# A change to a kernel

A Trainium2 kernel in raw Bass. Each change is traced through the code before it is run; then its result is given, and at the end why.

## The inputs

From the reference program:

~~~python
D_MODEL = 2048
BATCH = 1
SEQ = 256
DEPTH = 1
GLA_HEADS = 4
GLA_DK = (D_MODEL // 2) // GLA_HEADS
GLA_DV = D_MODEL // GLA_HEADS
GLA_GATE_RANK = 16
GLA_GATE_NORMALIZER = 16.0
GLA_CHUNK = 64
MLA_HEADS = 16
MLA_Q_RANK = D_MODEL // 4
MLA_KV_RANK = 512
MLA_NOPE = 128
MLA_ROPE = 64
MLA_V = 128
ROPE_THETA = 10000.0
Q_BLOCK = 128
FFN_HIDDEN = ((8 * D_MODEL // 3 + 255) // 256) * 256
NORM_EPS = 1e-6
N_MOD = 6
IN_WIDTHS = (GLA_HEADS * GLA_DK, GLA_HEADS * GLA_DK, GLA_HEADS * GLA_DV, GLA_HEADS * GLA_DV,
             GLA_GATE_RANK, MLA_Q_RANK, MLA_KV_RANK, MLA_ROPE, D_MODEL, D_MODEL)
IN_TOTAL = sum(IN_WIDTHS)
DEPTH_2 = 2
MEM_LEN = 256
HEAD_DIM = 128
MIX_W = D_MODEL
MEM_HEADS = 4
MEM_W = MEM_HEADS * HEAD_DIM
POOL_W = MIX_W - MEM_W
POOL_WINDOWS = (2, 4, 8, 16)
POOL_GROUPS = len(POOL_WINDOWS)
POOL_GC = POOL_W // POOL_GROUPS
NSA_W = MIX_W - MEM_W
NSA_HEADS = NSA_W // HEAD_DIM
NSA_KV_HEADS = 4
NSA_GROUP = NSA_HEADS // NSA_KV_HEADS
CMP_LEN = 32
def setup_inputs(seed=0):
    out = dict(first_inputs(seed))
    for name, value in second_inputs(seed + 1).items():
        if name != "x":
            out[name + "_2"] = value
    return out
def setup_inputs(seed=0):
    import zlib
    import numpy as np
    out = dict(_drawn_inputs(seed))
    spreads = {}
    factors = {'norm_mix_g': 8.0,
     'gla_onorm_g': 8.0,
     'mla_q_norm_g': 8.0,
     'mla_kv_norm_g': 8.0,
     'norm_ffn_g': 8.0,
     'mem_norm_g_2': 8.0,
     'a_pool_scale_2': 2.737,
     'kv_norm_g_2': 8.0,
     'cmp_pe_2': 4.339}
    for name, (base, spread) in spreads.items():
        noise = np.random.default_rng([zlib.crc32(name.encode()), seed]).standard_normal(out[name].shape)
        drawn = base * np.exp(spread * noise) if base else spread * noise
        out[name] = __import__('jax').numpy.asarray(drawn.astype(out[name].dtype))
    for name, factor in factors.items():
        out[name] = (out[name] * factor).astype(out[name].dtype)
    return out
~~~

## The kernel

This version passes the check below. Parts that the changes do not touch are left out, as marked.

~~~python
import math
from contextlib import ExitStack
import numpy as np
import concourse.bass as bass
from concourse import mybir
F32 = mybir.dt.float32
F32R = mybir.dt.float32r
I32 = mybir.dt.int32
ALU = mybir.AluOpType
ACT = mybir.ActivationFunctionType
AX = mybir.AxisListType
P = 128
S = 256
TT = S // P
D = 2048
DC = D // P
NT = 512
BLK = NT // P
EPS = 1e-6
GLA_H, GLA_DK, GLA_DV, RANK = 4, 256, 512, 16
LEVELS = 7
MLA_H, NOPE, ROPE, QR, KVR = 16, 128, 64, 512, 512
HALF_H = MLA_H // 2
FFN = 5632
FFN_PARTS = (6, 5)
MEM_H, HD = 4, 128
POOL_W, POOL_G, POOL_GC = 1536, 4, 384
NSA_H, NSA_G = 12, 4
CMP_LEN, CMP_STRIDE, CMP_HID = 32, 16, 256
NCMP = (S - CMP_LEN) // CMP_STRIDE + 1
# ... lines 31 to 52 left out
VECTORS = {}
# ... lines 54 to 65 left out
        at, w = CONST[name]
# ... lines 67 to 94 left out
class Product:
    def __init__(self, name, tiles, kp, kc=4, width=NT, split=True, mode="T", dmas=1, rider=0, late=False, across=False, flat=False):
        self.name, self.tiles, self.kp, self.kc, self.width = name, tiles, kp, kc, width
        self.split, self.mode, self.dmas, self.rider = split, mode, dmas, rider
        self.slots = kp + (kp // rider if rider else 0)
        for b in (2, 4):
            if (b * kp) % 4 == 0 and tiles % b == 0:
                break
        self.body, self.turns = (b, tiles // b) if tiles % b == 0 and (b * kp) % 4 == 0 else (tiles, 1)
        if late or flat:
            self.body, self.turns = tiles, 1
        self.order = [(tb, q) for tb in range(self.body) for q in range(kp)]
        if late:
            first = [(tb, q) for tb in range(2) for q in range(kp - 1)] + [(0, kp - 1), (1, kp - 1)]
            self.order = first + self.order[2 * kp:]
        if across:
            self.order = [(tb, q) for q in range(kp) for tb in range(tiles)]
# ... lines 112 to 117 stand in the diff
    return 1024 // STRIPS[s][1]
AHEAD_OF_ALL = [(0, 0)]
AFTER = {"mem_k0": [[(0, 1)], [(0, 2)], [(0, 3)], [(0, 4)]],
         "mem_v0": [[(0, 5)], [(0, 6)], [(0, 7)], [(1, 0), (1, 1)]],
# ... lines 122 to 137 left out
for _h, _n in enumerate(FFN_PARTS):
    PRODUCTS += [Product(f"ffn_in{_h}", 2 * _n, 4, mode="N", flat=True, rider=0 if _h else 4), Product(f"ffn_down{_h}", 4, _n, mode="N")]
PRODUCTS += [Product("pool_u", 3, 4), Product("pool_zu", 3, 4), Product("pool_qm", 1, 4), Product("pool_zm", 1, 4),
# ... lines 141 to 149 stand in the diff
             Product("nsa_zq", 3, 4), Product("nsa_qm", 1, 4), Product("nsa_zm", 1, 4),
             Product("nsa_out", 4, 4, mode="N", late=True)]
LAST_BY_HALVES = {"w_out": 1, "nsa_out": 2}
# ... lines 153 to 156 left out
G = {}
# ... lines 158 to 160 left out
USED = []
# ... lines 162 to 164 left out
def into_ring(kind, dmas, freed=1):
# ... lines 166 to 174 left out
_p = _s = _t = _d = 0
_a = STRIP_TILES
for _at in AHEAD_OF_ALL:
    strip_into_ring(*_at)
# ... lines 179 to 185 stand in the diff
        into_ring("ada" if _ada else "split" if _g.split else "plain", 1 if _ada else _g.dmas)
        for _at in AFTER[_g.name][_k] if _g.name in AFTER else ():
            strip_into_ring(*_at)
# ... lines 189 to 201 stand in the diff
    _g.precut = len(CUT_IN_NORM[_g.name][1]) if _g.name in CUT_IN_NORM else CUT_EARLY.get(_g.name, int(_g.first_ahead))
    G[_g.name] = _g
ADA_TILES = _a
class Norm:
    def __init__(self, name, n, split=True, sums="pairs", turns=False, tmp=False):
        self.name, self.n, self.split, self.sums, self.turns, self.tmp = name, n, split, sums, turns, tmp
# ... lines 208 to 212 left out
N = {}
_a = _c = _k = _m = _pl = _tm = _tu = _di = 0
for _g in NORMS:
    _g.k, _g.a0, _g.m0, _g.c0, _g.plain0, _g.tmp0, _g.turn0, _g.diag0 = _k, _a, _m, _c, _pl, _tm, _tu, _di
# ... lines 217 to 224 left out
    N[_g.name] = _g
# ... lines 226 to 234 left out
for _g in PRODUCTS:
    if _g.name in STEPS:
# ... lines 237 to 239 left out
class Steps:
    def __init__(self, eng, sem):
        self.eng, self.sem, self.n = eng, sem, 0
    def wait(self, ins):
        self.n += 1
        ins.then_inc(self.sem, 1)
        self.eng.wait_ge(self.sem, self.n)
def program(nc, A, out):
    with ExitStack() as ctx:
        def sem(name):
            return ctx.enter_context(nc.semaphore(name))
        base = (nc.sbuf_base + 63) // 64 * 64
        arena = ctx.enter_context(nc.sbuf_tensor("arena", [P, (nc.sbuf_usable_end - base - 64) // 4], F32))
        KB = 1024
        RAW, WHI, WLO, XB, HB, OB, BIG, SMALL = (k * KB for k in (0, 32, 48, 64, 80, 112, 144, 192))
# ... lines 255 to 262 stand in the diff
        o_hi = at("o_hi", OB, [P, DC, S], F32R)
        o_lo = at("o_lo", OB + 16 * KB, [P, DC, S], F32R)
        mem_rows = at("mem_rows", OB + 16 * KB, [P, TT, D])
# ... lines 266 to 330 left out
        kc = at("kc", BIG, [P, NSA_G, S])
        vc = at("vc", BIG + 4 * KB, [P, NSA_G, S])
        ks = at("ks", BIG + 8 * KB, [P, NSA_G, S])
        vs = at("vs", BIG + 12 * KB, [P, TT, NT])
        kw = at("kw", BIG + 16 * KB, [P, NSA_G, S])
# ... lines 336 to 346 stand in the diff
        small = [SMALL]
        def keep(name, shape, dt=F32):
            off = small[0]
# ... lines 350 to 377 left out
        tile_ps = [ctx.enter_context(nc.psum_tensor(f"tile_ps{i}", [P, 1024], F32)) for i in range(2)]
        misc_ps = [ctx.enter_context(nc.psum_tensor(f"misc_ps{i}", [P, 1024], F32)) for i in range(2)]
        bank = [misc_ps[i // 2][:, (i % 2) * 512:(i % 2 + 1) * 512] for i in range(4)]
# ... lines 381 to 384 left out
        def vec(name, i=0, n=1):
            a, _ = VECTORS[name]
            return cols[:, a + i:a + i + n]
        ident, ones = cst("ident"), cst("ones")
# ... lines 389 to 391 left out
        SCRATCH, SOURCE, DEST, GAIN = {}, {}, {}, {}
# ... lines 393 to 414 left out
        landed = [sem(f"landed{i}") for i in range(4)]
        cut_hi = sem("cut_hi")
        cut_lo = sem("cut_lo")
        piece_done = sem("piece_done")
# ... lines 419 to 453 left out
        gl_red, gl_o, gl_out = sem("gl_red"), sem("gl_o"), sem("gl_out")
        la_hi, la_lo, gla_rounded = sem("la_hi"), sem("la_lo"), sem("gla_rounded")
        ld_x_again = sem("ld_x_again")
# ... lines 457 to 463 stand in the diff
            return w.rearrange("(c p) n -> p c n", p=P)
        w_in = rows(A["w_in"][0])
        ada_w, w_out = rows(A["ada_w"][0]), rows(A["w_out"][0])
# ... lines 467 to 476 left out
        def ffn_cols(part):
            first = sum(FFN_PARTS[:part]) * NT
# ... lines 479 to 488 left out
        SRC = {"mem_k0": plain(mem_kv[0], 0), "mem_v0": plain(mem_kv[0], NT),
# ... lines 490 to 506 left out
        for n_, name in enumerate(("nsa_kc", "nsa_vc", "nsa_ks", "nsa_vs", "nsa_kw", "nsa_vw")):
# ... lines 508 to 516 left out
        def turns(eng, g, peel=False):
# ... lines 518 to 523 left out
        def do_next(steps):
            for do in steps:
                if do:
                    do()
                return
# ... lines 529 to 533 left out
        def in_groups(steps, sizes):
            at_ = [sum(sizes[:k]) for k in range(len(sizes))]
# ... lines 536 to 558 left out
        def placed(at_):
            return [at_.get(k) for k in range(max(at_) + 1)]
# ... lines 561 to 573 left out
        def tile_is_done(eng, g, i, tb):
            eng.wait_ge(piece_done, g.p0 + g.done_at[tb] + per(i, g.body * g.kp))
# ... lines 576 to 591 left out
        def strip_sums(s, n):
            base_ = bank[(3, 2, 3)[s]]
            part, b = n // (STRIPS[s][1] // P), n % (STRIPS[s][1] // P)
            at_ = part * DC + STRIPS[s][0] // P + b
            return base_[:, at_:at_ + 1]
        def psum_tile(g, tb):
            return tile_ps[(g.t0 + tb) % 2], taken[(g.t0 + tb) % 2]
        def pair_unit(h, tt, nk, scores, v, apart=1, **rest):
# ... lines 600 to 621 left out
        def nsa_units():
# ... lines 623 to 625 left out
            for h in range(0, NSA_H, 2):
                for tt in range(TT):
# ... lines 628 to 630 left out
                    at_ = slice(tt * NCMP, (tt + 1) * NCMP)
# ... lines 632 to 635 left out
                    for b, (k, v) in enumerate(((ks, vs), (kw, vw))):
                        units.append(pair_unit(
                            h, tt, nk, lambda h: [(nsa_q[:, h, q], k[:, group(h), 0:nk])],
                            lambda h: [v[:, j, gv(h)] for j in range(tt + 1)],
                            add=cst("causal")[:, 2 * P - nk:2 * P], gate=gate(1 + b), first=False, last=b == 1, **rest))
# ... lines 641 to 652 left out
        def _(sp):
            x_in, mem_in = A["x"][0], A["mem_2"][0]
            sp.dma_start(c_row[:], A["c"].rearrange("a (r p) -> (a r) p", p=P)).then_inc(ld_c, 16)
            sp.dma_start(const[:], A["const"]).then_inc(ld_const, 16)
            for tt in range(TT):
                sp.dma_start(mem_rows[:, tt], mem_in[tt * P:(tt + 1) * P]).then_inc(ld_mem[tt], 16)
            def free_slot(g, i, r):
# ... lines 660 to 667 stand in the diff
                    elif now:
                        sp.wait_ge(s_, BEFORE[kind][r - 3])
            def load_ada(g, i, tb, q):
                a, e, r = ada_place(g, tb, q)
                col = bass.ds(per(i, g.ada_tiles(g.body) * NT) + a * NT, NT)
                sp.dma_start(w_raw[r % 4][:].rearrange("p (c n) -> p c n", c=4),
                             ada_w[:, 4 * e:4 * e + 4, col]).then_inc(landed[r % 4], 16)
            def load_strip(s, n):
                r, (c0, w), nc_ = STRIP_RING[s, n], STRIPS[s], strip_chunks(s)
                if r >= 4:
                    free_slot(G["mem_k0"], 0, r)
                dst = w_raw[r % 4][:].rearrange("p (c a n) -> p c a n", c=nc_, a=2)
# ... lines 680 to 685 stand in the diff
                    for e, (tb, q) in enumerate(g.order):
                        free_slot(g, i, ring(g, tb, q))
                        slot = ring(g, tb, q) % 4
                        src = SRC[name](i, tb, g, q)
                        dst = w_raw[slot][:, 0:g.kc * g.width].rearrange("p (c n) -> p c n", c=g.kc)
                        parts = [(dst, src)]
                        if len(src.shape) == 4:
                            dst = dst.rearrange("p c (h e) -> p c h e", h=src.shape[2])
                            parts = [(dst[:, c], src[:, c]) for c in range(g.kc)]
                        elif name == "mla_kr":
                            parts = [(dst[:, :, k * ROPE:(k + 1) * ROPE], src) for k in range(2)]
                        assert len(parts) == g.dmas
                        for d_, s_ in parts:
                            sp.dma_start(d_, s_).then_inc(landed[slot], 16)
# ... lines 700 to 702 left out
                        if name in AFTER:
                            for s, n in AFTER[name][e]:
                                load_strip(s, n)
                            if name == "mem_k0" and e == 3:
                                sp.dma_start(x[:], x_in.rearrange("(t p) d -> p t d", p=P)).then_inc(ld_x, 16)
# ... lines 708 to 713 left out
            sp.wait_ge(piece_done, G["mem_v1"].p1)
            sp.dma_start(gk_w[0:RANK, :], A["gla_gk_w"][0]).then_inc(ld_gk, 16)
            sp.dma_start(gk_w[RANK:RANK + 1, :], A["gla_gk_b"]).then_inc(ld_gk, 16)
            load("gla_k")
            sp.dma_start(gla_const[:].rearrange("p a b c -> p (a b c)"), A["gla_const"]).then_inc(ld_gla, 16)
# ... lines 719 to 721 left out
            for hf in range(2):
                for name in ("mla_qn", "mla_qr", "mla_k", "mla_v"):
                    load(f"{name}{hf}")
            for name in ("mla_wo", "w_out", "ffn_in0", "ffn_down0", "ffn_in1", "ffn_down1",
# ... lines 726 to 733 stand in the diff
                tt, half = k // 2, k % 2
                sp.wait_ge(out_ready[half], tt + 1)
                cs = slice(half * (D // 2), (half + 1) * (D // 2))
                sp.dma_start(out[0, tt * P:(tt + 1) * P, cs], out_rows[:, tt, cs]).then_inc(st_out, 16)
            sp.wait_ge(st_out, 64)
            sp.wait_ge(st_mkv, 64)
        @block.gpsimd
        def _(pool):
            def mem_kv_load(i, after):
                pool.wait_ge(piece_done, G[after].p1)
# ... lines 744 to 754 left out
            def gate_to_row(i, part, mods):
# ... lines 756 to 759 left out
                if i == 0:
                    pool.wait_ge(piece_done, G["mla_wo"].p1)
# ... lines 762 to 767 left out
            pool.wait_ge(piece_done, G["gla_g"].p1)
# ... lines 769 to 771 left out
            pool.wait_ge(sw_turned, sum(FFN_PARTS))
            final_to_part(0)
            final_to_part(1)
            for tb in (2, 3):
                pool.wait_ge(row_gained, tb - 1)
                final_to_part(tb)
# ... lines 778 to 783 stand in the diff
        @block.tensor
        def _(pe):
            def mm(o, l, r, start, stop):
                return nc.tensor.matmul(o, l, r, start=start, stop=stop, skip_group_check=True)
            def product(name, x_hi, x_lo=None, ready=(), chunk_ready=None, between=(), peel=False):
                g, between = G[name], iter(between)
                for s_, v_ in ready:
                    pe.wait_ge(s_, v_)
                for i in turns(pe, g, peel):
                    for e_, (tb, q) in enumerate(g.order):
                        ps, tk = psum_tile(g, tb)
                        use = (g.t0 + tb) // 2
                        if use and q == 0:
                            pe.wait_ge(tk, use + per(i, g.body // 2))
                        if g.split:
                            s_ = g.s0 + e_
                            pe.wait_ge(cut_lo, s_ + 1 + per(i, g.body * g.kp))
                            slots = [w_hi[s_ % 2], w_lo[s_ % 2]]
                            passes = [(0, x_hi), (1, x_hi), (0, x_lo)]
                        else:
                            r = ring(g, tb, q)
                            pe.wait_ge(landed[r % 4], LANDED[r] + per(i, 16 * g.body * g.slots // 4))
                            slots, passes = [w_raw[r % 4]], [(0, x_hi)] + ([(0, x_lo)] if x_lo else [])
# ... lines 807 to 820 left out
                        for c in range(0 if by_halves else g.kc):
                            k = q * g.kc + c
                            begin, end = k == 0, k == g.kp * g.kc - 1
                            if tb == 0 and chunk_ready and (not peel or isinstance(i, int)):
                                for s_, v_ in chunk_ready(k):
                                    pe.wait_ge(s_, v_)
                            for a, (wi, xx) in enumerate(passes):
                                first, final = begin and a == 0, end and a == len(passes) - 1
                                xk = xx(tb, k)
                                if g.mode == "T":
                                    n = xk.shape[-1]
                                    pad = 1 if n == 1 else S
                                    for b in range((g.width + P - 1) // P):
                                        m = min(P, g.width - b * P)
                                        last = mm(ps[0:m, b * pad:b * pad + n], w[wi][:, c, b * P:b * P + m], xk,
                                                  first and (b * pad) % 512 == 0, final)
                                elif g.mode == "N":
# ... lines 838 to 845 stand in the diff
                                                  xk[:, gg * NCMP:(gg + 1) * NCMP], w[wi][:, c, :],
                                                  first and gg == 0, final)
                        last.then_inc(piece_done, 1)
# ... lines 849 to 854 stand in the diff
                pe.wait_ge(ada_done, 4 * (d + 1) + per(i, 4 * n))
                if d:
                    pe.wait_ge(ada_read, d + per(i, n))
# ... lines 858 to 867 left out
            def of(t, c0=0):
                return lambda tb, k: t[:, c0 + k, :]
# ... lines 870 to 916 left out
            def attention_steps(name, values=None):
                us, u0, f0 = UNITS[name], U0[name], FIN0[name]
                n, fins = len(us), [f0]
                def unit_step(s_):
                    if s_ + 1 < n:
                        e_ = s_ + 1
# ... lines 923 to 1103 left out
            for hf in range(2):
# ... lines 1105 to 1107 left out
                turn = rotations(f"mla_q{hf}", cst("rot_mla"), [mla_qr[:, c, :] for c in range(BLK)], f"mla_qr{hf}")
# ... lines 1109 to 1180 left out
                return [(taken[t % 2], t // 2 + 1)] if k % 3 == 0 else []
            product("pool_out", *o, chunk_ready=pooled_or_mem,
                    between=placed({**{k: do for k, do in enumerate([lambda: (mem_a_ready(), mem_a[0]())] + mem_a[1:])},
# ... lines 1184 to 1202 stand in the diff
            product("cmp_k2", of(hidden), ready=[(hid_ready, 1)])
            product("cmp_v2", of(hidden, 2))
            all_taken(pe, G["nsa_gl"])
# ... lines 1206 to 1213 left out
            in_zq, in_qm, in_zm, rest = nsa_woven(attention_steps("nsa"))
# ... lines 1215 to 1229 left out
        def _(act):
            own = Steps(act, act_step)
# ... lines 1232 to 1249 left out
            def cut(g, i, s_, p, r):
                act.wait_ge(landed[r % 4], LANDED[r] + per(i, 16 * g.body * g.slots // 4))
                if s_ >= 2:
                    act.wait_ge(piece_done, SPLIT_AT[s_ + i * g.body * g.kp - 2] + 1)
                for hf in halves(s_):
                    f(w_hi[s_ % 2][:, hf], w_raw[r % 4][:, hf], ACT.Copy).then_inc(cut_hi, 1)
# ... lines 1256 to 1262 left out
            held = []
            def let_go(cuts=None):
                while held and (cuts is None or held[0][0] <= cuts):
                    held.pop(0)[1]()
            def product(name, take=None, between=(), hold=False, later=()):
                g, between = G[name], iter(between)
                if g.split and not g.precut:
                    cut_first(g, 0)
                for i in range(g.turns):
                    for tb in range(g.body):
                        if g.split:
                            first = g.done_at[tb - 1] + 1 if tb else 1
                            for e in range(first, g.done_at[tb] + 1):
                                done = i == 0 and e < g.precut
                                if not done and not (e == g.body * g.kp and i == g.turns - 1 and not g.ahead):
                                    cut(g, i, g.s0 + e, g.p0 + e, ring_of(g, e))
                                let_go(e - first)
                                do_next(between)
                        let_go()
                        if take:
# ... lines 1283 to 1288 stand in the diff
                ps, tk = psum_tile(g, tb)
                tile_is_done(act, g, i, tb)
                take(i, tb, g, ps, tk)
            def copy_to(dst, func=ACT.Copy, scale=1.0, pre=()):
                def take(i, tb, g, ps, tk):
                    for s_, v_ in pre:
                        if tb == 0:
                            act.wait_ge(s_, v_)
                    d = dst(i, tb, g)
                    n = int(np.prod(d.shape[1:]))
                    src = ps[0:d.shape[0], 0:n]
                    if len(d.shape) == 3:
                        src = src.rearrange("p (a b) -> p a b", a=d.shape[1])
                    elif len(d.shape) == 4:
                        src = src.rearrange("p (a b c) -> p a b c", a=d.shape[1], b=d.shape[2])
                    f(d, src, func, scale=scale).then_inc(tk, 1)
                return take
            def chunks(t):
                return lambda i, tb, g: t[:, bass.ds(per(i, g.body * BLK) + tb * BLK, BLK), :]
# ... lines 1308 to 1332 left out
            def apply(name):
                n = N[name]
                cut_in_norm(name, -1)
                if n.split:
                    hi = DEST[name][0]
# ... lines 1338 to 1533 left out
            def latent_rows(name):
                n, dst = N[name], latent[name]
                def take(i, tb, g, ps, tk):
                    for tt in range(TT):
                        act.wait_ge(nm_sq, n.a0 + tt)
                        f(sq_out[:], ps[:, tt * NT:(tt + 1) * NT], ACT.Square, accum_out=row_var[:, tt:tt + 1]).then_inc(nm_sq, 1)
                    act.wait_ge(nm_var, n.k + 1)
                    f(row_rs[:, 0:TT], row_var[:, 0:TT], ACT.Sqrt).then_inc(nm_std, 1)
                    act.wait_ge(lat_root, 1 + (name == "ckv"))
                    act.wait_ge(piece_done, G["gla_wo"].p1)
                    for tt in range(TT):
                        last = f(dst[:, tt, :], ps[:, tt * NT:(tt + 1) * NT], ACT.Copy, scale=row_rs[:, tt:tt + 1])
                    last.then_inc(tk, 1)
                return take
            def latent_high(name):
                act.wait_ge(lat_turned, 1 + (name == "ckv"))
                hi = DEST[name][0]
# ... lines 1551 to 1566 left out
            def merged_high(tb):
                act.wait_ge(wo_turned, tb + 1)
                f(h_hi[:, BLK * tb:BLK * tb + BLK, :], misc_ps[0][:].rearrange("p (a b) -> p a b", a=BLK),
                  ACT.Copy).then_inc(wo_high, 1)
# ... lines 1571 to 1574 left out
            def silu_gate(part):
                def take(i, tb, g, ps, tk):
                    if tb % 2:
                        return
                    n = pairs_before(part) + tb // 2
                    if n:
                        act.wait_ge(sw_turned, n)
                    f(o_tmp[:, 0, :], ps[:], ACT.Silu).then_inc(tk, 1)
                return take
# ... lines 1584 to 1590 stand in the diff
            def spread_out(k):
                act.wait_ge(rs_spread, k + 1)
                f(rstd[:], bank[2][:, 0:S], ACT.Copy).then_inc(rs_ready, 1)
            def silu_tile(z):
                def later(tb, g):
# ... lines 1596 to 1598 left out
                    f(d, d, ACT.Silu).then_inc(z_gate, 1)
                return later
            def scaled_rows(dst):
                def take(i, tb, g, ps, tk):
                    for tt in range(TT):
                        last = f(dst[:, tt, :], ps[:, tt * NT:(tt + 1) * NT], ACT.Copy, scale=row_rs[:, tt:tt + 1])
                    last.then_inc(tk, 1)
                return take
# ... lines 1607 to 1632 left out
            def z_high(n_):
                act.wait_ge(zp_sum, n_ + 1)
                f(z_hi[n_][:], z_pe[:], ACT.Copy).then_inc(zp_hi, 1)
            product("nsa_ks", between=[None, None, None, lambda: z_high(0)])
            product("nsa_vs", scaled_rows(vs), between=[None, None, None, lambda: z_high(1)])
            def scale_x(tb):
                if tb >= 2:
                    act.wait_ge(row_turned, 2 * BLK + tb - 1)
                for tt in range(TT):
                    last = f(x_scaled[tb % 2][:, tt, :], x[:, tt, tb * NT:(tb + 1) * NT], ACT.Copy, scale=row_rs[:, tt:tt + 1])
                last.then_inc(xs_ready, 1)
            def nsa_high(tb):
# ... lines 1645 to 1660 stand in the diff
            product("cmp_k2", copy_to(lambda i, tb, g: k_cmp[:, :]))
            product("cmp_v2", copy_to(lambda i, tb, g: v_cmp[:, :]))
            in_zq, in_qm, in_zm, rest = nsa_woven(attention_steps("nsa"))
            product("nsa_zq", copy_to(chunks(silu_z), ACT.Silu), between=[None] * 4 + in_zq)
# ... lines 1665 to 1669 left out
        def _(dve):
            v = nc.vector
            own = Steps(dve, dve_step)
            def f32(t):
                return t.bitcast(F32)
            def cut(g, i, s_, p, r):
                for e, hf in enumerate(halves(s_)):
                    dve.wait_ge(cut_hi, 2 * s_ + e + 1 + per(i, 2 * g.body * g.kp))
                    ins = v.tensor_tensor(w_lo[s_ % 2][:, hf], w_raw[r % 4][:, hf], f32(w_hi[s_ % 2][:, hf]), ALU.subtract)
                ins.then_inc(cut_lo, 1)
# ... lines 1680 to 1688 left out
            held = []
            def let_go():
                while held:
                    held.pop(0)()
            def product(name, take=None, between=(), hold=False):
# ... lines 1694 to 1696 left out
                for i in range(g.turns):
                    for tb in range(g.body):
                        if g.split:
                            first = g.done_at[tb - 1] + 1 if tb else 1
                            for e in range(first, g.done_at[tb] + 1):
# ... lines 1702 to 1709 left out
                                if e == first:
                                    let_go()
                                do_next(between)
# ... lines 1713 to 1718 stand in the diff
            def read_ada(d):
                if d < ada_reads[0]:
                    return
# ... lines 1722 to 1724 left out
                v.tensor_reduce(mod[:, BLK * a:BLK * a + BLK], in_chunks(bank[3]), AX.X, ALU.add).then_inc(ada_read, 1)
            def ada_piece(g, i, tb, q):
# ... lines 1727 to 1730 left out
                dve.wait_ge(landed[r % 4], LANDED[r] + per(i, 16 * g.body * g.slots // 4))
# ... lines 1732 to 1735 left out
                for c in range(4):
# ... lines 1737 to 1739 left out
                    else:
# ... lines 1741 to 1744 left out
                        ins = v.scalar_tensor_tensor(acc, w[:, c, :], c_act[:, k:k + 1], acc, ALU.mult, ALU.add)
# ... lines 1746 to 1749 left out
            def strip_piece(s, n):
# ... lines 1751 to 1756 left out
                for c in range(nc_):
# ... lines 1758 to 1760 left out
                    else:
                        dve.wait_ge(strip_step, ops + c)
                        ins = v.scalar_tensor_tensor(acc, w[:, c, :], c_act[:, k:k + 1], acc, ALU.mult, ALU.add)
# ... lines 1764 to 1837 left out
            def apply(name, between=(), before={}):
# ... lines 1839 to 1851 left out
                for c in range(n.n + 1):
                    if c in before:
                        before[c]()
                    if c < n.n:
# ... lines 1856 to 1859 left out
                        if shift is None and n.turns:
                            ins = v.scalar_tensor_tensor(tmp[:, c % 2, :], turned_chunk(name, c), gain[:, c:c + 1], rstd[:],
# ... lines 1862 to 1894 left out
            def turn_key_heads(name, t, j):
                if j == 0:
                    all_taken(dve, G[name])
                turn_heads(t[0:32, 2 * j:2 * j + 2, :])
# ... lines 1899 to 1925 left out
                            z_tile = G["nsa_zq"].t0 + (u["chunk"] + u["apart"]) // BLK
# ... lines 1927 to 2233 left out
            def residual_low(name, tb):
                n = N[name]
                for c in range(BLK):
                    k = BLK * tb + c
                    if c % 2 == 0:
                        dve.wait_ge(nm_hi, n.c0 + k + 2)
                    src = misc_ps[tb % 2 if name == "nsa" else 0]
                    v.scalar_tensor_tensor(h_lo[:, k, :], src[:, c * S:(c + 1) * S], GAIN[name][:, k:k + 1],
                                           f32(h_hi[:, k, :]), ALU.mult, ALU.subtract).then_inc(nm_lo, 1)
            def by_root(dst, norms):
                def take(i, tb, g, ps, tk):
                    tile_is_done(dve, g, i, tb)
                    dve.wait_ge(rs_ready, norms)
                    v.tensor_tensor(dst(tb), in_chunks(ps[:]), rstd[:].unsqueeze(1).broadcast_to([P, BLK, S]),
                                    ALU.mult).then_inc(tk, 1)
                return take
            def four(t):
                return lambda tb: t[:, BLK * tb:BLK * tb + BLK, :]
            def pair_low(part, j):
                dve.wait_ge(sw_high, pairs_before(part) + j + 1)
                at_ = slice(BLK * j, BLK * j + BLK)
# ... lines 2255 to 2277 left out
            def centre(g_):
# ... lines 2279 to 2283 left out
                ins = v.scalar_tensor_tensor(run_b[:, cs, :], s_[:, cs, :], 0.5 ** (g_ + 1), u_t[:, cs, :],
# ... lines 2285 to 2296 left out
            def pool_take(i, tb, g, ps, tk):
# ... lines 2298 to 2302 left out
                for c in range(3):
                    cc = 3 * tb + c
                    ins = v.scalar_tensor_tensor(t[:, c, :], ps[:, c * S:(c + 1) * S], vec("a_pool_scale_2", cc),
# ... lines 2306 to 2315 left out
            def z_sum(n_, a):
                if a == 0:
                    if n_:
                        dve.wait_ge(zp_ready, n_)
                    all_taken(dve, G[("nsa_kc", "nsa_vc")[n_]])
                z = (kc, vc)[n_][:].rearrange("p g (n b) -> p b g n", b=CMP_STRIDE)[:, :, :, a:a + NCMP]
                for gg in range(NSA_G):
                    pe_ = vec("cmp_pe_2", n_ * CMP_LEN + 16 * a, 16).unsqueeze(2).broadcast_to([P, 16, NCMP])
                    ins = v.tensor_tensor(z_pe[:, 16 * a:16 * a + 16, gg * NCMP:(gg + 1) * NCMP], z[:, :, gg, :],
                                          pe_, ALU.add)
                if a:
                    ins.then_inc(zp_sum, 1)
            def z_low(n_):
                dve.wait_ge(zp_hi, n_ + 1)
                v.tensor_tensor(z_lo[n_][:], z_pe[:], f32(z_hi[n_][:]), ALU.subtract).then_inc(zp_ready, 1)
            product("nsa_kc", by_root(four(kc), 2), hold=True,
                    between=placed({0: lambda: residual_low("kv", 3), 2: lambda: row_roots(N["kv"])}))
# ... lines 2333 to 2343 stand in the diff
            product("nsa_gl")
            cut_first(G["nsa_zq"], 0)
            product("cmp_k2")
            product("cmp_v2")
            def gates_out():
                dve.wait_ge(gates_turned, 1)
                v.tensor_copy(gates[:], bank[3][:, 0:TT * 3 * NSA_H].rearrange("p (a b) -> p a b", a=TT)).then_inc(gates_ready, 1)
            in_zq, in_qm, in_zm, rest = nsa_woven(attention_steps("nsa"))
# ... lines 2352 to 2376 left out
~~~

## The check

Each version is built for the chip and then run in the instruction-level simulator with its race detector on. The run must end, and the outputs must be finite and agree with the reference within bounds. A version can fail by a data race, a semaphore race, a deadlock, NaN or inf, wrong values, a read of memory that it has not written, or a refusal by the build. The simulator fills memory that was never written with NaN and refuses most reads of bytes that still belong to an earlier tile.

## Change 1, to the kernel above

~~~diff
--- before.py
+++ after.py
@@ -112,6 +112,21 @@
         self.done_at = [self.order.index((tb, kp - 1)) + 1 for tb in range(self.body)]
     def ada_tiles(self, n):
         return n // self.rider if self.rider else 0
+class Pair:
+    def __init__(self, name, parts, turn):
+        self.name, self.parts, self.turn = name, parts, turn
+        self.split, self.rider, self.turns, self.dmas = True, 0, 1, 1
+        self.tiles = self.body = len(parts)
+        self.kp = self.slots = sum(p.kp for p in parts) // len(parts)
+        n, self.pieces = [0] * len(parts), []
+        for k in turn:
+            self.pieces.append((parts[k], n[k]))
+            n[k] += 1
+            if n[k] == parts[k].kp:
+                parts[k].done_at = [len(self.pieces)]
+        assert n == [p.kp for p in parts]
+    def ada_tiles(self, n):
+        return 0
 STRIPS = ((0, 512), (512, 1024), (1536, 512))
 STRIP_TILES = 8
 def strip_chunks(s):
@@ -141,9 +156,10 @@
              Product("pool_w", 4, 1, kc=3, width=POOL_GC), Product("pool_out", 4, 4, mode="N", late=True),
              Product("nsa_kc", 1, 4), Product("nsa_vc", 1, 4),
              Product("nsa_ks", 1, 4), Product("nsa_vs", 1, 4, mode="N"),
-             Product("nsa_kw", 1, 4), Product("nsa_vw", 1, 4, mode="N"),
-             Product("cmp_k1", 1, 4, kc=8, width=CMP_HID, mode="R"),
-             Product("cmp_v1", 1, 4, kc=8, width=CMP_HID, mode="R"),
+             Pair("kw_and_k1", (Product("nsa_kw", 1, 4), Product("cmp_k1", 1, 4, kc=8, width=CMP_HID, mode="R")),
+                  (0, 1, 0, 1, 0, 1, 1, 0)),
+             Pair("vw_and_v1", (Product("nsa_vw", 1, 4, mode="N"), Product("cmp_v1", 1, 4, kc=8, width=CMP_HID, mode="R")),
+                  (0, 1, 0, 1, 0, 1, 1, 0)),
              Product("nsa_q", 3, 4), Product("nsa_gl", 1, 1, kc=16, width=P),
              Product("cmp_k2", 1, 1, kc=2, width=HD, split=False),
              Product("cmp_v2", 1, 1, kc=2, width=HD, split=False, mode="C"),
@@ -179,7 +195,8 @@
 for _i, _g in enumerate(PRODUCTS):
     _g.r0, _g.p0, _g.s0, _g.t0, _g.a0, _g.d0 = len(LANDED), _p, _s, _t, _a, _d
     _g.at = []
-    for _k in range(_g.tiles * _g.slots):
+    _pair = isinstance(_g, Pair)
+    for _k in range(len(_g.pieces) if _pair else _g.tiles * _g.slots):
         _ada = _g.rider > 0 and _k % (_g.rider + 1) == _g.rider
         if not _ada:
             _g.at.append(len(LANDED))
@@ -189,13 +206,16 @@
     _g.at.append(len(LANDED))
     if _g.split:
         SPLIT_AT += range(_p, _p + _g.tiles * _g.kp)
-        USED += [_g.kc * _g.width] * (_g.tiles * _g.kp)
+        USED += [_q.kc * _q.width for _q, _ in _g.pieces] if _pair else [_g.kc * _g.width] * (_g.tiles * _g.kp)
     _p += _g.tiles * _g.kp
     _s += _g.tiles * _g.kp * _g.split
     _t += _g.tiles
     _a += _g.ada_tiles(_g.tiles)
     _d += _g.ada_tiles(_g.tiles)
     _g.p1, _g.t1 = _p, _t
+    for _k, _q in enumerate(_g.parts if _pair else ()):
+        _q.p0, _q.p1, _q.t0, _q.t1 = _g.p0, _p, _g.t0 + _k, _g.t0 + _k + 1
+        G[_q.name] = _q
     _next = PRODUCTS[_i + 1] if _i + 1 < len(PRODUCTS) else None
     _g.ahead = bool(_g.split and _next and _next.split and (_g.turns == 1 or _next.dmas == 1))
     _g.first_ahead = _i > 0 and PRODUCTS[_i - 1].ahead
@@ -255,8 +275,8 @@
         def at(name, off, shape, dt=F32):
             return nc.alloc_sbuf_tensor_at(name, shape, dt, offset=base + off)
         w_raw = [at(f"w_raw{i}", RAW + 8 * KB * i, [P, 2048]) for i in range(4)]
-        w_hi = [at(f"w_hi{i}", WHI + 8 * KB * i, [P, 2048], F32R) for i in range(2)]
-        w_lo = [at(f"w_lo{i}", WLO + 8 * KB * i, [P, 2048], F32R) for i in range(2)]
+        w_cut = at("w_cut", WHI, [P, 2, 2, 2048], F32R)
+        w_hi, w_lo = ([w_cut[:, part, i, :] for i in range(2)] for part in range(2))
         x = at("x", XB, [P, TT, D])
         h_hi = at("h_hi", HB, [P, DC, S], F32R)
         h_lo = at("h_lo", HB + 16 * KB, [P, DC, S], F32R)
@@ -336,11 +356,11 @@
         vw = at("vw", BIG + 20 * KB, [P, TT, NT])
         nsa_q = at("nsa_q", BIG + 24 * KB, [P, NSA_H, S])
         z_pe = at("z_pe", OB, [P, CMP_LEN, NSA_G * NCMP])
-        z_hi = [at(f"z_hi{i}", BIG + (24, 40)[i] * KB, [P, CMP_LEN, NSA_G * NCMP], F32R) for i in range(2)]
-        z_lo = [at("z_lo0", BIG + 32 * KB, [P, CMP_LEN, NSA_G * NCMP], F32R),
-                at("z_lo1", OB + 16 * KB, [P, CMP_LEN, NSA_G * NCMP], F32R)]
+        z_both = [at("z_both0", BIG + 24 * KB, [P, CMP_LEN, P], F32R), at("z_both1", OB + 16 * KB, [P, CMP_LEN, P], F32R)]
+        z_hi, z_lo = ([t[:, :, 64 * k:64 * k + NSA_G * NCMP] for t in z_both] for k in range(2))
         hidden = at("hidden", OB + 8 * KB, [P, 4, NSA_G * NCMP])
-        hid_rows = at("hid_rows", OB + 24 * KB, [NSA_G * NCMP, 2, CMP_HID])
+        hid_rows = at("hid_rows", BIG + 40 * KB, [P, 2, CMP_HID])
+        two_ident = at("two_ident", BIG + 42 * KB, [P, NSA_G * NCMP])
         gate_rows = at("gate_rows", OB + 26 * KB, [3 * NSA_H, S])
         v_cmp = at("v_cmp", OB + 30 * KB, [NCMP, NSA_G * HD])
         out_rows = at("out_rows", BIG + 16 * KB, [P, TT, D])
@@ -457,7 +477,7 @@
         at_s, at_masked, at_max, at_exp = sem("at_s"), sem("at_masked"), sem("at_max"), sem("at_exp")
         at_p, at_t, at_pt, at_o, at_fin = (sem(f"at_{n}") for n in ("p", "t", "pt", "o", "fin"))
         pl_t, pl_hi, pl_lo = sem("pl_t"), sem("pl_hi"), sem("pl_lo")
-        zp_sum, zp_hi, zp_ready = sem("zp_sum"), sem("zp_hi"), sem("zp_ready")
+        zp_sum, zp_hi, zp_ready, zp_pad = sem("zp_sum"), sem("zp_hi"), sem("zp_ready"), sem("zp_pad")
         hid_turned, hid_ready = sem("hid_turned"), sem("hid_ready")
         gates_turned, gates_ready = sem("gates_turned"), sem("gates_ready")
         def rows(w):
@@ -660,8 +680,8 @@
                 for kind, s_, n in (("split", cut_lo, g.body * g.kp * g.split),
                                     ("plain", piece_done, g.body * g.kp), ("ada", ada_done, 4 * g.ada_tiles(g.body)),
                                     ("strip", strip_step, 0)):
-                    r1 = r + g.body * g.slots
                     now = r >= 4 and KIND[r - 4] == kind
+                    r1 = r + (g.body * g.slots if g.turns > 1 else 0)
                     later = g.turns > 1 and KIND[r1 - 4] == kind
                     if later:
                         sp.wait_ge(s_, max(BEFORE[kind][r - 3] * now, BEFORE[kind][r1 - 3] - n) + per(i, n))
@@ -680,6 +700,13 @@
                 src = ada_w[:, :, 0:2 * D].rearrange("p c (a n) -> p c a n", a=2)[:, :, :, c0:c0 + w]
                 for c in range(nc_):
                     sp.dma_start(dst[:, c], src[:, n * nc_ + c]).then_inc(landed[r % 4], 16)
+            def load_pair(name):
+                g = G[name]
+                for e, (part, q) in enumerate(g.pieces):
+                    r = g.at[e]
+                    free_slot(g, 0, r)
+                    sp.dma_start(w_raw[r % 4][:, 0:part.kc * part.width].rearrange("p (c n) -> p c n", c=part.kc),
+                                 SRC[part.name](0, 0, part, q)).then_inc(landed[r % 4], 16)
             def load(name):
                 g = G[name]
                 for i in turns(sp, g):
@@ -726,8 +753,11 @@
                          "pool_u", "pool_zu", "pool_qm", "pool_zm"):
                 load(name)
             load("pool_w")
-            for name in ("pool_out", "nsa_kc", "nsa_vc", "nsa_ks", "nsa_vs", "nsa_kw", "nsa_vw",
-                         "cmp_k1", "cmp_v1", "nsa_q", "nsa_gl", "cmp_k2", "cmp_v2", "nsa_zq", "nsa_qm", "nsa_zm"):
+            for name in ("pool_out", "nsa_kc", "nsa_vc", "nsa_ks", "nsa_vs"):
+                load(name)
+            load_pair("kw_and_k1")
+            load_pair("vw_and_v1")
+            for name in ("nsa_q", "nsa_gl", "cmp_k2", "cmp_v2", "nsa_zq", "nsa_qm", "nsa_zm"):
                 load(name)
             load("nsa_out")
             for k in range(4):
@@ -778,6 +808,9 @@
             mem_kv_load(0, "pool_zm")
             pool.wait_ge(at_o, U0["mem_a"] + len(UNITS["mem_a"]))
             positions(1, "positions_2")
+            pool.wait_ge(piece_done, G["pool_out"].p1)
+            for n_ in range(2):
+                pool.memset(z_both[n_][:, :, NSA_G * NCMP:64].bitcast(F32), 0.0).then_inc(zp_pad, 1)
             mem_kv_load(1, "nsa_zm")
             pool.wait_ge(piece_done, G["nsa_zm"].p1)
             pool.dma_start(final_row[:], A["final_g_2"].unsqueeze(0).broadcast_to([P, D])).then_inc(ld_final, 16)
@@ -838,8 +871,6 @@
                                     for tt in range(TT):
                                         last = mm(ps[:, tt * 512:tt * 512 + g.width],
                                                   xk[:, tt * P:(tt + 1) * P], w[wi][:, c, 0:g.width], first, final)
-                                elif g.mode == "R":
-                                    last = mm(ps[0:NSA_G * NCMP, 0:g.width], xk, w[wi][:, c, :], first, final)
                                 else:
                                     for gg in range(NSA_G):
                                         last = mm(ps[0:NCMP, gg * HD:(gg + 1) * HD],
@@ -849,6 +880,35 @@
                         do_next(between)
                         if g.rider and q == g.kp - 1 and (tb + 1) % g.rider == 0:
                             ada_total(g, i, tb)
+            def side_by_side(name, operands, ready=(), between=()):
+                g, between = G[name], iter(between)
+                for e_, (part, q) in enumerate(g.pieces):
+                    ps, tk = psum_tile(part, 0)
+                    if q == 0:
+                        pe.wait_ge(tk, part.t0 // 2)
+                        for s_, v_ in ready if part.mode == "R" else ():
+                            pe.wait_ge(s_, v_)
+                    s_ = g.s0 + e_
+                    pe.wait_ge(cut_lo, s_ + 1)
+                    hi, lo = (t[s_ % 2][:, 0:part.kc * part.width].rearrange("p (c n) -> p c n", c=part.kc) for t in (w_hi, w_lo))
+                    for c in range(part.kc):
+                        k = q * part.kc + c
+                        begin, end = k == 0, k == part.kp * part.kc - 1
+                        if part.mode == "R":
+                            last = mm(ps[0:64 + NSA_G * NCMP, 0:2 * CMP_HID], operands[1][:, k, 0:64 + NSA_G * NCMP],
+                                      w_cut[:, :, s_ % 2, c * CMP_HID:(c + 1) * CMP_HID], begin, end)
+                            continue
+                        x_hi, x_lo = (t[:, k, :] for t in operands[0])
+                        for a, (w, x_) in enumerate(((hi, x_hi), (lo, x_hi), (hi, x_lo))):
+                            first, final = begin and a == 0, end and a == 2
+                            if part.mode == "T":
+                                for b in range(BLK):
+                                    last = mm(ps[:, b * S:(b + 1) * S], w[:, c, b * P:(b + 1) * P], x_, first and b % 2 == 0, final)
+                            else:
+                                for tt in range(TT):
+                                    last = mm(ps[:, tt * NT:(tt + 1) * NT], x_[:, tt * P:(tt + 1) * P], w[:, c, :], first, final)
+                    last.then_inc(piece_done, 1)
+                    do_next(between)
             def ada_total(g, i, tb):
                 a, n = g.a0 + tb // g.rider, g.ada_tiles(g.body)
                 d = a - g.a0 + g.d0
@@ -1184,19 +1244,20 @@
                                     **{k: lambda tb=tb: turn_residual("kv", tb) for tb, k in enumerate((9, 11, 14))}}))
             product("nsa_kc", *h, chunk_ready=as_normed("kv"),
                     between=placed({0: lambda: turn_residual("kv", 3), 3: lambda: spread_roots("kv")}))
-            for name in ("vc", "ks", "vs", "kw"):
+            for name in ("vc", "ks", "vs"):
                 product(f"nsa_{name}", *h)
+            side_by_side("kw_and_k1", ((h_hi, h_lo), z_both[0]), ready=[(zp_ready, 1), (zp_pad, 2)])
             turn_x_scaled = [lambda tb=tb: turn_residual("nsa", tb) for tb in range(BLK)]
-            product("nsa_vw", *h, between=turn_x_scaled)
-            for n_, kv in enumerate("kv"):
-                product(f"cmp_{kv}1", of(z_hi[n_]), of(z_lo[n_]), ready=[(zp_ready, n_ + 1)])
+            side_by_side("vw_and_v1", ((h_hi, h_lo), z_both[1]), ready=[(zp_ready, 2)],
+                 between=[turn_x_scaled[0], None, turn_x_scaled[1], None, turn_x_scaled[2], None, None, turn_x_scaled[3]])
             def turn_hidden():
                 all_taken(pe, G["cmp_v1"])
                 n60 = NSA_G * NCMP
                 for n_ in range(2):
                     for j in range(2):
-                        last = nc.tensor.transpose(bank[0][:, (2 * n_ + j) * n60:(2 * n_ + j + 1) * n60],
-                                                   hid_rows[:, n_, j * P:(j + 1) * P], ident[0:n60, 0:n60])
+                        at_ = 2 * n_ + j
+                        last = mm(bank[0][:, at_ * n60:(at_ + 1) * n60], hid_rows[0:64 + n60, n_, j * P:(j + 1) * P],
+                                  two_ident[0:64 + n60, :], at_ == 0, True)
                 last.then_inc(hid_turned, 1)
             product("nsa_q", *h, chunk_ready=as_normed("nsa"), between=placed({3: turn_hidden}))
             product("nsa_gl", *h)
@@ -1283,6 +1344,18 @@
                             held.append((0, lambda i=i, tb=tb: take_tile(g, take, i, tb)))
                         for k, do in enumerate(later):
                             held.append((k + 1, lambda i=i, tb=tb, do=do: do(i * g.body + tb, g)))
+                if not hold:
+                    let_go()
+            def side_by_side(name, takes, between=(), hold=False):
+                g, between = G[name], iter(between)
+                assert g.precut == 1
+                for e in range(1, len(g.pieces) + 1):
+                    cut(g, 0, g.s0 + e, g.p0 + e, g.at[e])
+                    let_go()
+                    do_next(between)
+                    for part, take in zip(g.parts, takes):
+                        if part.done_at[0] == e and take:
+                            held.append((0, lambda part=part, take=take: take_tile(part, take, 0, 0)))
                 if not hold:
                     let_go()
             def take_tile(g, take, i, tb):
@@ -1584,7 +1657,7 @@
             def residual_high(name, tb):
                 act.wait_ge(row_turned, BLK * ("pool", "kv", "nsa").index(name) + tb + 1)
                 if name == "nsa":
-                    act.wait_ge(piece_done, G["nsa_vw"].p0 + tb + 1)
+                    act.wait_ge(piece_done, G["vw_and_v1"].p0 + (1, 3, 5, 8)[tb])
                 for c in range(BLK):
                     k = BLK * tb + c
                     f(h_hi[:, k, :], misc_ps[tb % 2 if name == "nsa" else 0][:, c * S:(c + 1) * S], ACT.Copy, scale=GAIN[name][:, k:k + 1]).then_inc(nm_hi, 1)
@@ -1645,16 +1718,14 @@
                 residual_high("nsa", tb)
                 if tb < 2:
                     scale_x(tb + 2)
-            product("nsa_kw", between=placed({2: lambda: scale_x(0), 3: lambda: scale_x(1)}))
-            product("nsa_vw", scaled_rows(vw), between=placed({tb + 1: lambda tb=tb: nsa_high(tb) for tb in range(3)}))
+            side_by_side("kw_and_k1", (None, None), between=placed({4: lambda: scale_x(0), 6: lambda: scale_x(1)}))
+            side_by_side("vw_and_v1", (scaled_rows(vw), None), hold=True,
+                 between=placed({2: lambda: nsa_high(0), 4: lambda: nsa_high(1), 6: lambda: nsa_high(2)}))
             n60 = NSA_G * NCMP
-            for n_, kv in enumerate("kv"):
-                product(f"cmp_{kv}1", copy_to(lambda i, tb, g: hid_rows[:, n_, :], ACT.Silu),
-                        between=() if n_ else [lambda: nsa_high(3)])
             def copy_hidden():
                 act.wait_ge(hid_turned, 1)
-                f(hidden[:], bank[0][:, 0:4 * n60].rearrange("p (a b) -> p a b", a=4), ACT.Copy).then_inc(hid_ready, 1)
-            product("nsa_q", copy_to(chunks(nsa_q)), between=placed({4: copy_hidden}))
+                f(hidden[:], bank[0][:, 0:4 * n60].rearrange("p (a b) -> p a b", a=4), ACT.Silu).then_inc(hid_ready, 1)
+            product("nsa_q", copy_to(chunks(nsa_q)), between=placed({0: lambda: nsa_high(3), 4: copy_hidden}))
             product("nsa_gl", copy_to(lambda i, tb, g: gate_rows[:, :], ACT.Sigmoid), hold=True)
             cut_first(G["nsa_zq"], 0)
             let_go()
@@ -1713,6 +1784,17 @@
                         let_go()
                         if take:
                             held.append(lambda i=i, tb=tb: take(i, tb, g, *psum_tile(g, tb)))
+                if not hold:
+                    let_go()
+            def side_by_side(name, takes, between=(), hold=False):
+                g, between = G[name], iter(between)
+                for e in range(1, len(g.pieces) + 1):
+                    cut(g, 0, g.s0 + e, g.p0 + e, g.at[e])
+                    let_go()
+                    do_next(between)
+                    for part, take in zip(g.parts, takes):
+                        if part.done_at[0] == e and take:
+                            held.append(lambda part=part, take=take: take(0, 0, part, *psum_tile(part, 0)))
                 if not hold:
                     let_go()
             ada_reads = [0]
@@ -2333,11 +2415,20 @@
             product("nsa_vc", by_root(four(vc), 2))
             product("nsa_ks", by_root(four(ks), 2), between=[None, lambda: z_sum(0, 0), lambda: z_sum(0, 1)])
             product("nsa_vs", between=[lambda: z_low(0), lambda: z_sum(1, 0), lambda: z_sum(1, 1)])
-            product("nsa_kw", by_root(four(kw), 2), between=[lambda: z_low(1)])
-            product("nsa_vw", between=placed({tb + 1: lambda tb=tb: residual_low("nsa", tb) for tb in range(3)}))
-            product("cmp_k1", between=[lambda: residual_low("nsa", 3)])
-            product("cmp_v1")
-            product("nsa_q", between=placed({**{2 * i_ + j: lambda name=name, t=t, j=j: turn_key_heads(name, t, j)
+            def hidden_sum(n_):
+                def take(i, tb, g, ps, tk):
+                    tile_is_done(dve, g, i, tb)
+                    rows_ = slice(0, 64 + NSA_G * NCMP)
+                    own.wait(v.tensor_copy(hid_rows[rows_, n_, :], ps[rows_, 0:CMP_HID]))
+                    v.tensor_tensor(hid_rows[rows_, n_, :], hid_rows[rows_, n_, :], ps[rows_, CMP_HID:2 * CMP_HID], ALU.add).then_inc(tk, 1)
+                return take
+            def stacked_identity():
+                v.tensor_tensor(two_ident[:], ident[:, 0:NSA_G * NCMP], ident[:, 64:64 + NSA_G * NCMP], ALU.add)
+            side_by_side("kw_and_k1", (by_root(four(kw), 2), hidden_sum(0)), between=[lambda: z_low(1), stacked_identity], hold=True)
+            side_by_side("vw_and_v1", (None, hidden_sum(1)), hold=True,
+                 between=placed({2 * tb + 2: lambda tb=tb: residual_low("nsa", tb) for tb in range(3)}))
+            product("nsa_q", between=placed({**{2 * i_ + j: lambda name=name, t=t, j=j: (residual_low("nsa", 3) if (name, j) == ("nsa_ks", 0) else None,
+                                                                                         turn_key_heads(name, t, j))
                                                 for i_, (name, t) in enumerate((("nsa_ks", ks), ("nsa_kw", kw))) for j in range(2)},
                                              **{4 * tb + 6 + j: lambda tb=tb, j=j: turn_query_heads(tb, j)
                                                 for tb in range(2) for j in range(2)}}))
~~~

### Trace

1. Hunks in order.
- `Pair`: interleaves two products and sets `done_at`.
- PRODUCTS: tile order becomes kw, k1, vw, v1.
- Counting loop: ring, `USED`, and `p0`, `t0` of the parts.
- `w_cut` replaces `w_hi`, `w_lo`.
- `z_both`, moved `hid_rows`, new `two_ident`.
- Semaphore `zp_pad`.
- `free_slot`: `r1`; `load_pair`; load order.
- Pool: two memsets.
- PE: mode R leaves `product`; `side_by_side`; `turn_hidden` becomes matmuls into `bank[0]`.
- ACT: `side_by_side`, new wait in `residual_high`, Silu moved to `copy_hidden`.
- DVE: `side_by_side`, `hidden_sum`, `stacked_identity`, `residual_low("nsa", 3)` moved.

2. Counts. The turn (0,1,0,1,0,1,1,0) puts part 0 at pieces 0, 2, 4, 7 and part 1 at 1, 3, 5, 6, so `done_at` is 8 and 7. `tiles * kp` = 2·4 = 8 pieces, and both parts use 2048 columns. `ahead` is true for `nsa_vs` and both pairs (split, one turn), so `first_ahead` gives `precut` 1 unless the unprinted `CUT_EARLY` or `CUT_IN_NORM` name a pair. `g.at[8]` is the next product's first slot. `r1` feeds only `later`, which needs `turns > 1`, so that edit changes no wait.

3. Layout. `w_cut[:, part, i]` sits at WHI + 16 KB·part + 8 KB·i, the old addresses. `z_both0` takes 32·128·4 = 16 KB, BIG+24 to BIG+40. `hid_rows` takes BIG+40 to 42 and `two_ident` 240 bytes from BIG+42, inside the 48 KB of BIG. `z_both1` takes OB+16 to OB+32. `nsa_q`, `gate_rows` and `v_cmp` overlap these, but they are written after later tiles finish, and the Trainium skill (TensorE) states that matmuls complete in program order. The placement of `x_scaled` is left out; it is written while `z_both1` is live.

4. Are all columns of the new stationary operand written? The matmul reads `[:, k, 0:124]`. `z_high` writes 0:60, `z_low` writes 64:124, the memset writes 60:64, all under the name `z_both`. Columns 124:128 are never written and never read. PE waits `(zp_ready, 1), (zp_pad, 2)` before the first R piece; value 2 needs both memsets, which also covers the second pair by PE order. No unwritten byte is read.

5. Does the memset hit live data? `z_both1` lies on `o_lo`, read by `pool_out`; `pool.wait_ge(piece_done, G["pool_out"].p1)` precedes the memset and closes that. The earlier tenants of BIG+24 are left out. The memset bytes are disjoint from those ACT and DVE write. The target is SBUF, legal for GpSimd. It is written as F32 and read as F32R; on a build rule for that the Trainium skill does not say.

6. R matmul. The output `ps[0:124, 0:512]` is one bank; the moving operand is [128, 2, 256], the hi and lo halves of chunk c, in which a later step of 4096 elements stays inside the row. `begin` holds at k = 0 only and `end` at k = 31. Rows 0:60 hold z_hi·(w_hi | w_lo), rows 64:124 hold z_lo·(w_hi | w_lo), rows 60:64 zeros. The two parts use tiles T and T+1, hence different `tile_ps`, so neither first matmul clears the other's bits. The T branch starts at b = 0 and 2, the bank starts, and the N branch starts each `tt` in its own bank.

7. Sum and turn. `hidden_sum` copies columns 0:256, waits on itself through `own.wait`, then adds columns 256:512 with one PSUM input. `two_ident[p, j]` is 1 at p = j and p = 64 + j, so each matmul gives `hid[j] + hid[64+j]` transposed, shape [128, 60]. Only `at_ == 0` starts; the Trainium skill (PSUM) states that later matmuls on disjoint columns find their bits clear and overwrite. Silu now follows the full sum, as it must. The values match the old ones plus the lo·lo term.

8. Is `two_ident` ordered before PE reads it? `stacked_identity` has no increment. It is issued at e = 2 of the first pair; later DVE instructions include the `own.wait` steps and the `tk` increments of both `hidden_sum` calls, and `turn_hidden` opens with `all_taken(pe, G["cmp_v1"])`, whose body is left out. The DVE queue is strict FIFO, and dozens of waited DVE instructions lie between, so that wait carries the write.

9. Tile release. Each tile gets one `tk` increment: kw from DVE, k1 from DVE, vw from ACT, v1 from DVE. `pe.wait_ge(tk, part.t0 // 2)` equals the old `use`. k1 needs vs taken: ACT's `product("nsa_vs")` is not held and takes it after cutting piece 0. vw needs kw taken: that take is held from e = 8 and released after DVE's cut 1 of the second pair, which needs ACT's cut 1, which needs only piece 7 of the first pair. `hidden_sum(0)` is released after cut 8, which needs piece 6. `nsa_q` tile 0 needs vw taken: ACT releases it by `let_go(0)` after its cut 1, which needs the pair's piece 7. No cycle forms.

10. Overwriting `h_hi`, `h_lo`. vw reads chunks 4tb to 4tb+3 at pieces 0, 2, 4, 7, finished at `p0` + 1, 3, 5, 8, which is the tuple in `residual_high`. `residual_low` waits on `nm_hi` behind it. PE turns x after pieces 0, 2, 4, 7. ACT runs `nsa_high(0..2)` after cuts 3, 5, 7, which need pieces 1, 3, 5, all after the matching turn. `scale_x(2)` and `scale_x(3)` come in `nsa_high(0)` and `(1)`, ahead of turns 2 and 3; cuts 4 and 5 are not blocked by them. The waits inside `turn_residual` are left out. Block 3 is made after cut 1 of `nsa_q` and needed at its piece 3.

11. `bank[0]` is half of `misc_ps[0]`, last read by `residual_low("nsa", 2)`. `turn_hidden` follows piece 3 of `nsa_q`, and `chunk_ready=as_normed("nsa")` gates chunks 8 to 11 in piece 2; its body is left out. `copy_hidden` keeps its `hid_turned` wait. `z_low(1)` waits `zp_hi` 2, raised during ACT's `nsa_vs`, and gives `zp_ready` 2 before the second pair.

12. Weighing. No printed line yields a race, a cycle, an unwritten read or a wrong sum. The open points are the F32 memset into an F32R operand, a possible build refusal, and the unprinted place of `x_scaled` against the larger `z_both1`. The riskiest new access is the 124-column read of `z_both`, closed by `ready=[(zp_ready, 1), (zp_pad, 2)]`. The version is expected to pass.

Verdict before the run: it passes the check (chance of passing: 60 in 100).

### Result

The version passed the check. It also gave the right result on a Trainium2 chip.

## Why change 1 passed

A near version read memory that it had not written, or went out of bounds:

~~~text
RuntimeError: Attempt to read data for sbuf tensor w_both1_58 (id: 16) accessed memory that's potentially conflicting with
  - w_hi1_54 (line 276, 
~~~

From that version to this one (the hunks that bear on the fault; 3 others are left out):

~~~diff
--- before.py
+++ after.py
@@ -276,7 +276,6 @@
             return nc.alloc_sbuf_tensor_at(name, shape, dt, offset=base + off)
         w_raw = [at(f"w_raw{i}", RAW + 8 * KB * i, [P, 2048]) for i in range(4)]
-        w_hi = [at(f"w_hi{i}", WHI + 8 * KB * i, [P, 2048], F32R) for i in range(2)]
-        w_lo = [at(f"w_lo{i}", WLO + 8 * KB * i, [P, 2048], F32R) for i in range(2)]
-        w_both = [at(f"w_both{i}", WHI + 8 * KB * i, [P, 2, 4096], F32R) for i in range(2)]
+        w_cut = at("w_cut", WHI, [P, 2, 2, 2048], F32R)
+        w_hi, w_lo = ([w_cut[:, part, i, :] for i in range(2)] for part in range(2))
         x = at("x", XB, [P, TT, D])
         h_hi = at("h_hi", HB, [P, DC, S], F32R)
@@ -897,5 +897,5 @@
                         if part.mode == "R":
                             last = mm(ps[0:64 + NSA_G * NCMP, 0:2 * CMP_HID], operands[1][:, k, 0:64 + NSA_G * NCMP],
-                                      w_both[s_ % 2][:, :, c * CMP_HID:(c + 1) * CMP_HID], begin, end)
+                                      w_cut[:, :, s_ % 2, c * CMP_HID:(c + 1) * CMP_HID], begin, end)
                             continue
                         x_hi, x_lo = (t[:, k, :] for t in operands[0])
~~~

The mode R matmul reads the high and low halves of a cut weight as one moving operand of shape [128, 2, 256]. The `cut` steps on ACT and DVE write those halves through `w_hi[s_ % 2]` and `w_lo[s_ % 2]`. The rule comes from the check and the message: the simulator refuses most reads of bytes that still belong to another tensor.

In the near version `w_both{i}` was a separate allocation at `WHI + 8 * KB * i` with shape `[P, 2, 4096]`. Its addresses were right: the step of 4096 elements is 16 KB, the distance from WHI to WLO. But no printed line writes under that name, so the read of `w_both1` met bytes owned by `w_hi1`, the pair the message names.

The passing version allocates `w_cut` once and takes the halves as views: `w_hi, w_lo = ([w_cut[:, part, i, :] for i in range(2)] for part in range(2))`. The cuts and the read `w_cut[:, :, s_ % 2, c * CMP_HID:(c + 1) * CMP_HID]` now touch one tensor, ordered by `pe.wait_ge(cut_lo, s_ + 1)`. The furthest element, 4096 + 2048 + 2047 = 8191, stays inside the row of 8192.

The alias addressed the same bytes under the same wait, so it would likely have read the right data on a chip (not run).

The trace in hindsight. Steps 3 and 6 covered the weights: same addresses, and an access inside the row. They never asked under which name those bytes are written; step 4 asked that only of `z_both`, and step 12 ranked that read as riskiest, while the near version broke at the weight read. The result settles the F32 memset into the F32R operand, the place of `x_scaled` against `z_both1`, and `precut` being 1. Steps 2, 3, 5, 8, 10 and 11 rested on left-out lines: `CUT_EARLY` and `CUT_IN_NORM`, the place of `x_scaled`, the earlier tenants of BIG+24, `all_taken`, `turn_residual` and `as_normed`.

To carry over. When a change reads two separately written SBUF buffers as one operand, check that the wide read and the writes are views of one allocated tensor. A second allocation over the same addresses, read where the bytes were last written under another name, is in most cases refused by the simulator at that read, even with the right offsets and waits.
